# A change to a kernel

A Trainium2 kernel in raw Bass. Each change is traced through the code before it is run; then its result is given, and at the end why.

## The inputs

From the reference program:

~~~python
D_MODEL = 2048
BATCH = 1
SEQ = 256
DEPTH = 1
CHUNK = 64
RET_WIDTH = D_MODEL // 2
RET_HEADS = 8
RET_HEAD_DIM = RET_WIDTH // RET_HEADS
SSM_WIDTH = D_MODEL - RET_WIDTH
SSM_GROUP = 16
SSM_GROUPS = SSM_WIDTH // SSM_GROUP
SSM_STATE = 64
D_FF = -(-8 * D_MODEL // (3 * 256)) * 256
IN_WIDTH = 4 * RET_WIDTH + SSM_WIDTH
ROPE_BASE = 10000.0
EPS = 1e-6
kernel_name = "hybrid_retention_s5_block"
_drawn_inputs = setup_inputs
def setup_inputs(seed: int = 0) -> dict:
    key = jax.random.key(seed)
    ks = jax.random.split(key, 24)
    f32 = jnp.float32
    L = DEPTH
    def nrm(k, shape, scale):
        return jax.random.normal(k, shape, f32) * scale
    def gain(k, shape):
        return 1.0 + 0.02 * jax.random.normal(k, shape, f32)
    n = jnp.arange(SSM_STATE, dtype=f32)
    return {
        "x": nrm(ks[0], (BATCH, SEQ, D_MODEL), 1.0),
        "norm_mix_g": gain(ks[1], (L, D_MODEL)),
        "w_in": nrm(ks[2], (L, D_MODEL, IN_WIDTH), D_MODEL ** -0.5),
        "ret_gn_g": gain(ks[3], (L, RET_WIDTH)),
        "ssm_a_re": -0.5 + 0.01 * nrm(ks[4], (L, SSM_GROUPS, SSM_STATE), 1.0),
        "ssm_a_im": math.pi * n + 0.01 * nrm(ks[5], (L, SSM_GROUPS, SSM_STATE), 1.0),
        "ssm_log_dt": jax.random.uniform(ks[6], (L, SSM_GROUPS), f32, math.log(1e-3), math.log(1e-1)),
        "ssm_b_re": nrm(ks[7], (L, SSM_GROUPS, SSM_STATE, SSM_GROUP), (2 * SSM_GROUP) ** -0.5),
        "ssm_b_im": nrm(ks[8], (L, SSM_GROUPS, SSM_STATE, SSM_GROUP), (2 * SSM_GROUP) ** -0.5),
        "ssm_c_re": nrm(ks[9], (L, SSM_GROUPS, SSM_GROUP, SSM_STATE), (2 * SSM_STATE) ** -0.5),
        "ssm_c_im": nrm(ks[10], (L, SSM_GROUPS, SSM_GROUP, SSM_STATE), (2 * SSM_STATE) ** -0.5),
        "ssm_d": nrm(ks[11], (L, SSM_WIDTH), 1.0),
        "ssm_w_glu": nrm(ks[12], (L, SSM_WIDTH, SSM_WIDTH), SSM_WIDTH ** -0.5),
        "ssm_b_glu": nrm(ks[13], (L, SSM_WIDTH), 0.01),
        "ssm_out_g": gain(ks[14], (L, SSM_WIDTH)),
        "w_out": nrm(ks[15], (L, D_MODEL, D_MODEL), D_MODEL ** -0.5),
        "norm_ffn_g": gain(ks[16], (L, D_MODEL)),
        "w_gate": nrm(ks[17], (L, D_MODEL, D_FF), D_MODEL ** -0.5),
        "w_up": nrm(ks[18], (L, D_MODEL, D_FF), D_MODEL ** -0.5),
        "w_down": nrm(ks[19], (L, D_FF, D_MODEL), D_FF ** -0.5),
        "norm_final_g": gain(ks[20], (D_MODEL,)),
    }
def setup_inputs(seed=0):
    import zlib
    import numpy as np
    out = dict(_drawn_inputs(seed))
    spreads = {}
    factors = {'norm_mix_g': 2.801,
     'ret_gn_g': 54.652,
     'ssm_a_re': 200.0,
     'ssm_b_glu': 45.616,
     'ssm_out_g': 100.96,
     'norm_ffn_g': 18.974,
     'norm_final_g': 23.685,
     'ssm_a_im': 44.008,
     'ssm_log_dt': 45.848,
     'ssm_b_re': 61.48,
     'ssm_b_im': 60.192,
     'ssm_c_re': 60.696,
     'ssm_c_im': 61.384}
    for name, (base, spread) in spreads.items():
        noise = np.random.default_rng([zlib.crc32(name.encode()), seed]).standard_normal(out[name].shape)
        drawn = base * np.exp(spread * noise) if base else spread * noise
        out[name] = __import__('jax').numpy.asarray(drawn.astype(out[name].dtype))
    for name, factor in factors.items():
        out[name] = (out[name] * factor).astype(out[name].dtype)
    return out
~~~

## The kernel

This version passes the check below. Parts that the changes do not touch are left out, as marked.

~~~python
from contextlib import ExitStack
import numpy as np
import concourse.bass as bass
from concourse import mybir
P = 128
D_MODEL = 2048
SEQ = 256
TOK = SEQ // P
CHUNK = 64
HEADS = 8
HEAD_DIM = 128
RET_W = D_MODEL // 2
GROUPS, STATE, CH = 64, 64, 16
# ... lines 14 to 18 left out
LOC, NCH = 8, 32
KPAD = 2 * LOC - 1
RAW = 4
SPL = 4
CK = 2 * NCOL
GRP = KB // 2
# ... lines 25 to 41 left out
N_VEC = V_COUNT + 32
BG = 8
NB = GROUPS // BG
HALF = GROUPS // 2
HB = NB // 2
CBUF, TBUF = 3, 2
PARAM_AT = 9
# ... lines 49 to 77 stand in the diff
SIDE_FIRST = (GLU0 + 3, GLU0 + 4)
SIDE_FIRST_LOW = (GLU0 + 4,)
WARM = 4
def build(nc, A, out):
    ctx = ExitStack()
    def sb(name, shape, dt=F32):
        return ctx.enter_context(nc.sbuf_tensor(name, shape, dt))
    def overlay(*layers):
        made, size = {}, 0
        for layer in layers:
            with ExitStack() as scope:
                for name, shape, dt in layer:
                    made[name] = scope.enter_context(nc.sbuf_tensor(name, shape, dt))
                size = max(size, sum(4 * int(np.prod(s[1:])) for _, s, _ in layer))
        sb("room_" + layers[0][0][0], [P, size // 4])
        return made
    def sem(name):
        return ctx.enter_context(nc.semaphore(name))
    with ctx:
        raw = sb("raw", [P, RAW, CK])
        w_hi = sb("w_hi", [P, SPL, CK], F32R)
        w_lo = sb("w_lo", [P, SPL, CK], F32R)
        actA_hi = sb("actA_hi", [P, 8, SEQ], F32R)
        actA_lo = sb("actA_lo", [P, 8, SEQ], F32R)
        m = overlay(
# ... lines 103 to 106 left out
        m = overlay([("x2", [P, TOK, D_MODEL], F32)],
                    [("state", [P, GROUPS, NCH], F32), ("swapped", [P, GROUPS, NCH], F32)],
                    [("below_kT", [P, GROUPS, NCH], F32), ("kT", [P, HEADS, SEQ], F32)],
                    [("warm", [P, NCOL], F32)])
        x2, state, swapped, kT, warm = (m[k] for k in ("x2", "state", "swapped", "kT", "warm"))
        m = overlay([("qT", [P, HEADS, SEQ], F32)], [("u_tok", [P, TOK, 1024], F32)],
                    [("cosA", [P, HALF, NCH], F32), ("sinA", [P, HALF, NCH], F32)])
        qT, u_tok, cosA, sinA = m["qT"], m["u_tok"], m["cosA"], m["sinA"]
        ret = qT
        m = overlay([("u_loc", [P, GROUPS, NCH], F32)],
                    [("ffE_hi", [P, 4, SEQ], F32R), ("ffE_lo", [P, 4, SEQ], F32R)])
        u_loc, ffE_hi, ffE_lo = (m[k] for k in ("u_loc", "ffE_hi", "ffE_lo"))
        m = overlay(
            [("v", [P, TOK, RET_W], F32), ("sg", [P, TOK, RET_W], F32)],
            [("below_uT", [P, TOK, RET_W], F32), ("uT", [P, 8, SEQ], F32)],
            [("below_cosB", [P, TOK, RET_W], F32), ("cosB", [P, HALF, NCH], F32), ("sinB", [P, HALF, NCH], F32)],
            [("below_y1", [P, TOK, RET_W], F32), ("y1", [P, 2, LOC, HB, 2, CH], F32)],
# ... lines 124 to 128 left out
        m = overlay(
            [("b_im", [P, GROUPS, CH], F32), ("above_b_im", [P, 2, GROUPS, CH], F32), ("b_re", [P, GROUPS + 1, CH], F32),
             ("c", [P, 2, GROUPS, CH], F32), ("pr", [P, LOC + 1, GROUPS], F32), ("pi", [P, LOC + 1, GROUPS], F32)],
# ... lines 132 to 137 left out
        sb("to_128", [P, 16])
        m = overlay(
            [("cl", [P, CBUF, BG, LOC + 1, CH], F32), ("k_tab", [P, TBUF, BG, P], F32),
             ("decays", [P, HALF, NCH], F32)],
            [("below_wb_t", [P, BG, LOC + 1, CH], F32), ("wb_t", [P, BG, LOC, CH], F32), ("above_wb_t", [P, P], F32),
             ("wb0", [P, BG, LOC, CH], F32), ("below_wb1", [P, P], F32),
             ("wb1", [P, BG, LOC, CH], F32), ("wb2", [P, BG, LOC, CH], F32)],
# ... lines 145 to 154 left out
        m = overlay(
            [("wbT", [P, 2, BG, P], F32)],
            [("dec", [P, 2, TOK, SEQ], F32), ("sT", [P, 2, TOK, SEQ], F32)],
        )
        wbT, dec, sT = (m[k] for k in ("wbT", "dec", "sT"))
        cl_t = sb("cl_t", [P, BG, LOC + 1, CH])
        kst = sb("kst", [P, 2, 2, KPAD * CH])
        vec = sb("vec", [P, N_VEC])
        ident = sb("ident", [P, P])
        ones = sb("ones", [P, 1])
        par = sb("par", [P, 3, GROUPS])
# ... lines 166 to 172 stand in the diff
        ss = sb("ss", [P, 5, TOK])
        ss4 = sb("ss4", [P, 2, 4, TOK])
        rstd = sb("rstd", [P, 5, TOK])
        bn = sb("bn", [P, 2 * HEADS, 6])
        mv = sb("mv", [P, 2 * HEADS, 2])
        rv = sb("rv", [P, 2 * HEADS])
        rret = sb("rret", [P, 2 * HEADS])
        ps = ctx.enter_context(nc.psum_tensor("ps", [P, 8, NCOL], F32))
        R_MIX, R_SSM, R_FFN, R_FIN = range(4)
        u_dram = nc.dram_tensor("u_scratch", (RET_W, SEQ), F32, kind="Internal").ap()
        k_dram = nc.dram_tensor("k_scratch", (NB, 2, P, KPAD * CH), F32, kind="Internal").ap()
# ... lines 184 to 186 left out
        d_u = [sem(f"d_u{i}") for i in range(2)]
        d_xtok = [sem(f"d_xtok{i}") for i in range(TOK)]
        d_b, d_c = sem("d_b"), sem("d_c")
        d_swap = [sem(f"d_swap{i}") for i in range(2)]
        d_swap_back = [sem(f"d_swap_back{i}") for i in range(2)]
        d_dec = [sem(f"d_dec{i}") for i in range(2)]
        d_ktab = [sem(f"d_ktab{i}") for i in range(TBUF)]
        d_kst = [sem(f"d_kst{i}") for i in range(2)]
        d_vec, d_par, d_rope, d_dsk, d_ident, d_xres, d_gfin, d_out = (sem(n) for n in (
            "d_vec", "d_par", "d_rope", "d_dsk", "d_ident", "d_xres", "d_gfin", "d_out"))
        names = (
            "high_done low_done pe_done xh_ready xl_ready proj_free dve_step pool_step angles_ready turn_step decays_ready scanned state_ready "
# ... lines 199 to 205 stand in the diff
        S = {n: sem(n) for n in names}
        block = ctx.enter_context(nc.Block())
        def in_col(n):
            return IN_COLS[n // GRP]
        def chunk_source(n):
            if n < GLU0:
                c, k = in_col(n), 2 * (n % GRP)
# ... lines 213 to 227 left out
        def h2(kb, part):
            if kb < 8:
                return (actA_hi, actA_lo)[part][:, kb, :]
            return (h2B_hi, h2B_lo)[part][:, kb - 8, :]
        def act_block(kb, part):
            if kb < 8:
                return (actA_hi, actA_lo)[part][:, kb, :]
            return (actB_hi, actB_lo)[part][:, kb - 8, :]
        def wide(x, k):
            return x[:, k].unsqueeze(2).to_broadcast([P, GROUPS, CH])
        def s5_group(b):
            return slice(BG * b, BG * (b + 1))
# ... lines 240 to 248 left out
        def _(sp):
            def load(n, src, turn=None):
                slot = n % RAW
                if turn is not None:
                    sp.wait_ge(S["low_done"], turn * TURN + (n - RAW + 1))
                elif n >= RAW:
                    sp.wait_ge(S["low_done"], n - RAW + 1)
                glu = turn is None and GLU0 <= n < RET0
                sp.dma_start((raw4 if glu else raw2)[:, slot], src).then_inc(d_raw[slot], 16)
            def load_decay(h):
                if h < 2:
                    sp.wait_ge(S["v_mm"], NB)
                else:
                    sp.wait_ge(S["sT_ready"], h - 1)
                sp.dma_start(dec[:, h % 2], A["decay"][h]).then_inc(d_dec[h % 2], 16)
            def before(n):
                if n < KB // 2:
                    sp.dma_start(xT[:, 2 * n:2 * n + 2], A["xT"][:, 2 * n:2 * n + 2]).then_inc(d_xT[n], 16)
                for t in range(TOK):
                    if n == 6 + 2 * t:
                        sp.dma_start(x_tok[:, t], A["x_tok"][:, t]).then_inc(d_xtok[t], 16)
                if n == 9:
                    sp.dma_start(ident[:], A["ident"]).then_inc(d_ident, 16)
                if n == 10:
                    sp.dma_start(b_re[:, 0:GROUPS], A["bc"][:, 0]).then_inc(d_b, 16)
                    sp.dma_start(b_im[:], A["bc"][:, 1]).then_inc(d_b, 16)
                if n == 13:
                    sp.dma_start(c_tab[:], A["bc"][:, 2:4]).then_inc(d_c, 16)
# ... lines 277 to 283 stand in the diff
                        load_decay(h)
                if n == GLU0 + 9:
                    sp.wait_ge(S["y1T_mm"], 4)
                    sp.wait_ge(S["score_mm"], HEADS)
                    sp.dma_start(x2[:], A["x_tok"]).then_inc(d_xres, 16)
            for n in range(LOOP0):
                before(n)
                load(n, chunk_source(n))
            sp.wait_ge(S["ret_ready"], 2)
            sp.dma_start(g_final[:], A["g_final"]).then_inc(d_gfin, 16)
            with sp.Fori(0, FG - 1) as j:
# ... lines 295 to 308 left out
            for i in range(3):
                t, h = divmod(i, 2)
                sp.wait_ge(S["fin_ready"], i + 1)
                sp.dma_start(out[:, t, 1024 * h:1024 * (h + 1)], x_gain[:, t, 1024 * h:1024 * (h + 1)]
                             ).then_inc(d_out, 16)
            sp.wait_ge(d_out, 64)
        @block.scalar
        def _(act):
            def high(n, turn=None, at=None):
# ... lines 318 to 326 left out
                nc.scalar.activation(w_hi[:, s % SPL], raw[:, s % RAW], ACT.Copy).then_inc(S["high_done"], 1)
            def xh(r):
# ... lines 329 to 331 left out
                for kb in (2 * r, 2 * r + 1):
                    nc.scalar.activation(act_block(kb, 0), xT[:, kb], ACT.Copy, scale=vec[:, V_MIX + kb:V_MIX + kb + 1]
# ... lines 334 to 337 left out
            nc.scalar.activation(half[:, 0:1], warm[:, 0:1], ACT.Copy).then_inc(S["table_ready"], 1)
            def ret_out(p):
                act.wait_ge(S["head_mm"], 2 * p + 2)
                nc.scalar.activation(ret[:, 2 * p:2 * p + 2].rearrange("p h s -> p (h s)"), ps[:, 7],
                                     ACT.Copy).then_inc(S["out_free"], 1)
# ... lines 343 to 354 left out
            def qk_evac(i):
# ... lines 356 to 359 left out
                nc.scalar.activation(dst.rearrange("p (a b) s -> p a (b s)", a=2), ps[:, 4:6], ACT.Copy
                                     ).then_inc(S["qk_free"], 1)
            def side(n):
# ... lines 363 to 369 left out
                                         accum_out=ss[:, R_MIX, t:t + 1]).then_inc(S["ss_ready"], 1)
                if n == 16:
                    act.wait_ge(d_c, 16)
                    for x, scale in ((0, vec[:, V_SGN + 1:V_SGN + 2]), (1, -1.0)):
                        c_flat = c_tab[:, x].rearrange("p g c -> p (g c)")
                        nc.scalar.activation(c_flat, c_flat, ACT.Copy, scale=scale).then_inc(S["c_ready"], 1)
                if n == 8:
# ... lines 377 to 383 stand in the diff
                    if gi == 0:
                        act.wait_ge(S["rstd_mix_ready"], 1)
                    act.wait_ge(S["pe_done"], GRP * (gi + 1))
                    for t in range(TOK):
                        src = ps[:, 2 * (gi % 2) + t]
                        scale = rstd[:, R_MIX, t:t + 1]
                        half_ = (c % 2) * NCOL
                        if c >= 8:
                            dst, func = u_tok[:, t, half_:half_ + NCOL], ACT.Copy
                        elif c >= 6:
                            dst, func = sg[:, t, half_:half_ + NCOL], ACT.Silu
                        elif c >= 4:
                            dst, func = v[:, t, half_:half_ + NCOL], ACT.Copy
                        else:
                            dst, func = qs[:, t], ACT.Copy
                            if gi == 4 and t == 0:
                                act.wait_ge(S["wb_ready"], NB)
                            if t == 0 and gi > 4:
                                act.wait_ge(S["qr_ready"], gi - 4)
                        if gi == 8 and t == 0:
                            act.wait_ge(S["y1T_mm"], 4)
                        nc.scalar.activation(dst, src, func, scale=scale).then_inc(S["proj_free"], 1)
                for h in range(2):
                    if n == U_TR[h] + 4:
                        act.wait_ge(S["uT_mm"], h + 1)
                        nc.scalar.activation(uT[:, 4 * h:4 * h + 4].rearrange("p (a b) s -> p a (b s)", a=2),
                                             ps[:, 4:6], ACT.Copy).then_inc(S["u_copied"], 1)
                for b in range(NB):
                    if n == WB_AT[b]:
                        if b == 0:
                            act.wait_ge(d_b, 32)
                        if b >= 3:
                            act.wait_ge(S["wb_mm"], b - 2)
                        nc.scalar.activation(wb[b % 3][:, :, 0], b_re[:, s5_group(b)], ACT.Copy
                                             ).then_inc(S["wb0_ready"], 1)
                    if n == TR_AT[b] + 4:
                        act.wait_ge(S["wb_mm"], b + 1)
                        if b >= 2:
# ... lines 422 to 434 stand in the diff
                            act.wait_ge(S["const_ready"], 1)
                        if b >= 2:
                            act.wait_ge(d_kst[b % 2], 16 * (b // 2))
                        nc.scalar.activation(kst_w[:, b % 2, :, LOC - 1:], ps[:, 6, 0:2 * P]
                                             .rearrange("p (h d c) -> p h d c", h=2, c=CH), ACT.Copy
                                             ).then_inc(S["kpsum_free"], 1)
                    if n == Y_AT[b] + 4:
                        act.wait_ge(S["y_mm"], b + 1)
                        if b == 0:
                            act.wait_ge(S["state_ready"], 2)
                        nc.scalar.activation(y1[:, b // HB, :, b % HB].rearrange("p j a c -> p a j c"),
                                             ps[:, Y_BANK[b], 0:2 * P].rearrange("p (a j c) -> p a j c", a=2, j=LOC),
                                             ACT.Gelu_apprx_tanh).then_inc(S["y1_ready"], 1)
                for h in range(2):
                    if n == TURN_AT[h]:
                        turn_tables(h)
                    if n == DECAYS_AT[h]:
# ... lines 452 to 456 left out
                        nc.scalar.activation(decays[:, :, 1:], scr[:, 0, HALF * h:HALF * (h + 1)].unsqueeze(2)
                                             .to_broadcast([P, HALF, NCH - 1]), ACT.Copy
                                             ).then_inc(S["decays_ready"], 1)
                for i in range(4):
                    if n == QK_TR[i] + 4:
                        qk_evac(i)
                    if n == HEAD_AT[2 * i + 1] + 4:
                        ret_out(i)
                    if n == Y1T_OUT[i]:
                        y1T_out(i)
                for h in range(2):
                    if n == Y1T_AT[h]:
                        act.wait_ge(S["y1T_ready"], 2 * h + 2)
                        act.wait_ge(S["y_mm"], NB)
                        nc.scalar.activation(y1T_parts[h][0][:], y1T[:, 4 * h:4 * h + 4], ACT.Copy
                                             ).then_inc(S["y1T_hi_ready"], 1)
# ... lines 473 to 483 left out
            def y1T_out(r):
                h, part = divmod(r, 2)
                act.wait_ge(S["y1T_mm"], r + 1)
                if r == 0:
                    act.wait_ge(S["cl_ready"], NB)
                dst = y1T[:, 4 * h:4 * h + 4].rearrange("p q (j k) -> p j q k", j=LOC)
                nc.scalar.activation(dst[:, 4 * part:4 * part + 4].rearrange("p j q k -> p q j k"),
                                     ps[:, (7, 6)[h]].rearrange("p (j q k) -> p q j k", j=4, q=4), ACT.Copy
                                     ).then_inc(S["y1T_ready"], 1)
            def glu_pair(p):
                act.wait_ge(S["pe_done"], GLU0 + GLU_END[p])
                for j in range(2):
                    c8 = 2 * p + j
                    nc.scalar.activation(zT[:, c8], ps[:, 2 * (p % 2) + j, 0:SEQ], ACT.Sigmoid,
                                         bias=vec[:, V_BGLU + c8:V_BGLU + c8 + 1]).then_inc(S["sig_ready"], 1)
            def glu_half(q):
# ... lines 500 to 502 left out
                for c in range(4):
                    c8 = 4 * q + c
                    nc.scalar.activation(actB_hi[:, c8], zT[:, c8], ACT.Copy,
                                         scale=vec[:, V_OUTG + c8:V_OUTG + c8 + 1]).then_inc(S["ssm_hi"], 1)
            def ret_high(q):
                for p in (2 * q, 2 * q + 1):
                    act.wait_ge(S["retT_mm"], p + 1)
                    for h in range(2):
                        nc.scalar.activation(actA_hi[:, 2 * p + h], ps[:, 4 + p, SEQ * h:SEQ * (h + 1)], ACT.Copy,
                                             scale=vec[:, V_RETG + 2 * p + h:V_RETG + 2 * p + h + 1]
                                             ).then_inc(S["ret_hi"], 1)
            def h2_high(c):
                act.wait_ge(S["h2_mm"], c + 1)
                for k in range(4):
                    kb = 4 * c + k
                    src = ps[:, 4 + 2 * (c % 2) + k // 2, SEQ * (k % 2):SEQ * (k % 2 + 1)]
                    nc.scalar.activation(h2(kb, 0), src, ACT.Copy, scale=vec[:, V_FFN + kb:V_FFN + kb + 1]
# ... lines 520 to 542 left out
            def ffT_high(count):
                act.wait_ge(S["ffT_mm"], count)
                nc.scalar.activation(ffT_hi[:].rearrange("p (a b) s -> p a (b s)", a=2), ps[:, 4:6], ACT.Copy
# ... lines 546 to 550 left out
            def turn(j, last=False):
                for c in range(SPL, TURN + SPL):
# ... lines 553 to 556 left out
                    if last and c == 2 * GRP + 8:
                        act.wait_ge(S["ffT_mm"], FG)
                        nc.scalar.activation(ffE_hi[:].rearrange("p (a b) s -> p a (b s)", a=2), ps[:, 0:2], ACT.Copy
# ... lines 560 to 575 left out
            nc.scalar.activation(x_gain[:, 1, 1024:2048], x_gain[:, 1, 1024:2048], ACT.Copy, scale=rstd[:, R_FIN, 1:2]
# ... lines 577 to 580 left out
        def _(dve):
            steps = [0]
            def link(ins):
                steps[0] += 1
                ins.then_inc(S["dve_step"], 1)
# ... lines 586 to 613 left out
            def angles():
# ... lines 615 to 623 left out
                link(ts(scr[:, 11], scr[:, 10], LOC / (2 * np.pi), None, ALU.mult))
# ... lines 625 to 658 left out
            def s5_powers(done):
# ... lines 660 to 663 left out
                tr = cl_t[:].rearrange("p g d c -> p (g d c)")[:, 0:4 * GROUPS].rearrange("p (a g) -> p a g", a=4)
                ti = cl_t[:].rearrange("p g d c -> p (g d c)")[:, 4 * GROUPS:8 * GROUPS].rearrange(
                    "p (a g) -> p a g", a=4)
                complex_mul(pr[:, done + 1:2 * done + 1], pi[:, done + 1:2 * done + 1],
                            pr[:, 1:done + 1], pi[:, 1:done + 1], times(pr, done, done), times(pi, done, done),
                            tr[:, 0:done], ti[:, 0:done])
# ... lines 670 to 674 left out
            def of_groups(x, b, n):
                return x[:, s5_group(b)].unsqueeze(2).to_broadcast([P, BG, n, CH])
            def of_powers(x, b, first, n):
                return x[:, first:first + n, s5_group(b)].rearrange("p d g -> p g d").unsqueeze(3).to_broadcast(
                    [P, BG, n, CH])
            def wb_table(b):
# ... lines 681 to 687 left out
                tt(o, of_groups(b_re, b, LOC - 1), of_powers(pr, b, 1, LOC - 1), ALU.mult)
                link(tt(t, of_groups(b_im, b, LOC - 1), of_powers(pi, b, 1, LOC - 1), ALU.mult))
                tt(o, o, t, ALU.add).then_inc(S["wb_ready"], 1)
            def input_factors():
                p_r, p_i = pr[:], pi[:]
                t = cl_t[:].rearrange("p g d c -> p (g d c)").rearrange("p (x d g) -> p x d g", x=2, g=GROUPS)
                def every(x):
                    return scr[:, x].unsqueeze(1).to_broadcast([P, LOC + 1, GROUPS])
# ... lines 696 to 701 left out
            def angle_table(h):
# ... lines 703 to 707 left out
                link(tt(c[:], scr[:, 2, HALF * h:HALF * (h + 1)].unsqueeze(2).to_broadcast([P, HALF, NCH]),
                        vec[:, V_COUNT:V_COUNT + NCH].unsqueeze(1).to_broadcast([P, HALF, NCH]), ALU.mult))
                link(ts(flat(s[:]), flat(c[:]), MAGIC, None, ALU.add))
                stt(flat(c[:]), flat(s[:]), -MAGIC, flat(c[:]), ALU.add, ALU.subtract).then_inc(S["angles_ready"], 1)
            def scan_states(h):
                dve.wait_ge(d_swap[h], 32)
# ... lines 714 to 731 left out
            def cl_table(b):
# ... lines 733 to 737 left out
                if b == 2:
                    dve.wait_ge(S["wb_mm"], NB)
                if b >= CBUF:
                    dve.wait_ge(S["y_mm"], b - CBUF + 1)
                tt(o, of_groups(c_tab[:, 0], b, LOC + 1), of_powers(pr, b, 0, LOC + 1), ALU.mult)
                link(tt(cl_t[:], of_groups(c_tab[:, 1], b, LOC + 1), of_powers(pi, b, 0, LOC + 1), ALU.mult))
                tt(o, o, cl_t[:], ALU.add).then_inc(S["cl_ready"], 1)
            def rotate(i):
                if i == 0:
                    dve.wait_ge(d_rope, 16)
                dve.wait_ge(S["proj_free"], 2 * (4 + i) + 2)
                if i:
                    dve.wait_ge(S["qk_mm"], i)
                four = [P, 4, HEAD_DIM]
                x = [qs[:, t].rearrange("p (h d) -> p h d", h=4) for t in range(TOK)]
                y = [qr[:, t].rearrange("p (h d) -> p h d", h=4) for t in range(TOK)]
                for t in range(TOK):
                    last = tt(y[t], x[t], rope[:, t, 0].unsqueeze(1).to_broadcast(four), ALU.mult)
                for t in range(TOK):
                    for a in range(2):
                        lo_, hi_ = slice(64 * a, 64 * a + 64), slice(64 * (1 - a), 64 * (1 - a) + 64)
                        last = tt(rot[:, t].rearrange("p (h d) -> p h d", h=4)[:, :, lo_], x[t][:, :, hi_],
                                  rope[:, t, 1, lo_].unsqueeze(1).to_broadcast([P, 4, 64]), ALU.mult)
# ... lines 761 to 769 left out
            def head_stats(p):
                dve.wait_ge(S["out_free"], p + 1)
                last = None
                for k in range(4 * p, 4 * p + 4):
                    last = nc.vector.bn_stats(bn[:, k], ret[:, k // 2, P * (k % 2):P * (k % 2 + 1)])
                link(last)
                for k in range(4 * p, 4 * p + 4):
                    last = nc.vector.bn_aggr(mv[:, k], bn[:, k])
                if p % 2:
                    last.then_inc(S["bn_ready"], 1)
            def normalise(q):
                dve.wait_ge(S["rret_ready"], q + 1)
                for h in range(4 * q, 4 * q + 4):
                    for t in range(TOK):
                        g = sg[:, t, P * h:P * (h + 1)]
                        last = ts(g, g, rret[:, 2 * h + t:2 * h + t + 1], None, ALU.mult)
                link(last)
                for h in range(4 * q, 4 * q + 4):
                    for t in range(TOK):
                        o = ret[:, h, P * t:P * (t + 1)]
                        last = stt(o, o, mv[:, 2 * h + t, 0:1], sg[:, t, P * h:P * (h + 1)], ALU.subtract, ALU.mult)
                last.then_inc(S["ret_ready"], 1)
            def y1_low(q):
                dve.wait_ge(S["y1T_hi_ready"], q + 1)
                hi, lo = y1T_parts[q]
                tt(lo[:], y1T[:, 4 * q:4 * q + 4], hi[:].bitcast(F32), ALU.subtract).then_inc(S["y1T_lo_ready"], 1)
            def glu_half(q):
                dve.wait_ge(S["sig_ready"], 4 * q + 4)
# ... lines 798 to 803 left out
            def ret_low(q):
                for p in (2 * q, 2 * q + 1):
                    dve.wait_ge(S["ret_hi"], 2 * p + 2)
                    for h in range(2):
                        gain_low(actA_lo[:, 2 * p + h], ps[:, 4 + p, SEQ * h:SEQ * (h + 1)], V_RETG + 2 * p + h,
                                 actA_hi[:, 2 * p + h]).then_inc(S["ret_lo"], 1)
# ... lines 810 to 849 left out
            def side(n):
# ... lines 851 to 860 left out
                for h in range(2):
                    if n == ANGLE_AT[h]:
                        angle_table(h)
                    if n == SCAN_AT[h]:
                        scan_states(h)
                    if n == BACK_AT[h]:
# ... lines 867 to 869 left out
                for b in range(NB):
                    if n == WB_AT[b]:
                        wb_table(b)
                    if n == CL_AT[b]:
                        cl_table(b)
                    if n == K_AT[b] + 4:
                        dve.wait_ge(S["kpsum_free"], b + 1)
                        diag = kst_w[:, b % 2, :, LOC - 1]
# ... lines 878 to 887 left out
                for q in range(2):
                    if n == Y1T_AT[q]:
                        y1_low(q)
                    if n == NORM_AT[q]:
# ... lines 892 to 969 left out
        def _(pool):
            steps = [0]
            def link(ins):
                steps[0] += 1
                ins.then_inc(S["pool_step"], 1)
# ... lines 975 to 982 left out
            nc.gpsimd.memset(kst_w[:, 0, :, 0:LOC - 1], 0.0)
            nc.gpsimd.memset(kst_w[:, 1, :, 0:LOC - 1], 0.0).then_inc(S["const_ready"], 1)
# ... lines 985 to 994 left out
            nc.gpsimd.memset(state[:, :, 0], 0.0).then_inc(S["zero_ready"], 1)
            def u_local(h):
# ... lines 997 to 1001 left out
                for i in range(LOC):
                    pool.dma_start(u_loc[i * CH:(i + 1) * CH, groups],
                                   u_dram.rearrange("(g c) (i k) -> i c g k", c=CH, k=NCH)[LOC - 1 - i, :, groups]
                                   ).then_inc(d_u[h], 16)
            def swap(h, signal):
                x, y = state_half(h)
                for a in range(2):
                    pool.dma_start(y[STATE * a:STATE * (a + 1)], x[STATE * (1 - a):STATE * (2 - a)]
                                   ).then_inc(signal[h], 16)
# ... lines 1011 to 1013 left out
            def load_k(b):
                pool.wait_ge(d_kst[b % 2], 16 * (b // 2 + 1))
                if b == 0:
                    pool.wait_ge(S["wb_mm"], NB)
                if b >= TBUF:
                    pool.wait_ge(S["y_mm"], b - TBUF + 1)
                for i in range(LOC):
                    pool.dma_start(k_tab[i * CH:(i + 1) * CH, b % TBUF],
                                   k_dram[b].rearrange("h (q r) w -> r (h q) w", r=2 * CH)[0:CH, :, i * CH:i * CH + P]
                                   ).then_inc(d_ktab[b % TBUF], 16)
            for h in range(2):
                u_local(h)
            pool.wait_ge(S["v_free"], HB)
            swap(0, d_swap)
            pool.wait_ge(S["scanned"], 1)
            swap(0, d_swap_back)
            pool.wait_ge(S["v_free"], NB)
            swap(1, d_swap)
            store_k(0)
            load_k(0)
            store_k(1)
            pool.wait_ge(S["scanned"], 2)
            swap(1, d_swap_back)
            load_k(1)
            for b in range(2, 6):
                store_k(b)
                load_k(b)
            for q in range(2):
                if q == 0:
                    for b in range(6, NB):
                        store_k(b)
                        load_k(b)
                pool.wait_ge(S["bn_ready"], q + 1)
                at = slice(8 * q, 8 * q + 8)
                link(ts(rv[:, at], mv[:, at, 1], 1.0, EPS, ALU.mult, ALU.add))
                rsqrt(rret[:, at], rv[:, at], S["rret_ready"], 8)
# ... lines 1050 to 1066 left out
        def _(pe):
            mm, tr = nc.tensor.matmul, nc.tensor.transpose
            def three(o, x_hi, x_lo, h, l, first, last):
                mm(o, x_hi, h, start=first, stop=False)
                mm(o, x_hi, l, start=False, stop=False)
                return mm(o, x_lo, h, start=False, stop=last)
            def column_chunk(n, s, blocks, banks, first, last):
                for k in range(2):
                    at = slice(NCOL * k, NCOL * (k + 1))
                    hi, lo = blocks[k]
                    for t in range(TOK):
                        tok = slice(P * t, P * (t + 1))
                        ins = three(ps[:, banks + t], hi[:, tok], lo[:, tok], w_hi[:, s, at], w_lo[:, s, at],
                                    first and k == 0, last and k == 1)
                        if 2 * k + t == 3:
                            ins.then_inc(S["pe_done"], 1)
# ... lines 1083 to 1092 left out
            def u_transposes(h):
                pe.wait_ge(S["proj_free"], 2 * h + 2)
# ... lines 1095 to 1097 left out
                else:
                    pe.wait_ge(S["wbT_ready"], sum(t < U_TR[1] for t in TR_AT))
                for blk in range(4 * h, 4 * h + 4):
                    for t in range(TOK):
                        at = (blk % 2) * SEQ + t * P
                        ins = tr(ps[:, 4 + blk // 2 % 2, at:at + P], u_tok[:, t, P * blk:P * (blk + 1)], ident[:])
                ins.then_inc(S["uT_mm"], 1)
            def wb_transposes(b, part):
                if part == 1:
# ... lines 1107 to 1109 left out
                    if b:
                        pe.wait_ge(S["wbT_ready"], b)
                for g in range(4 * (part - 1), 4 * part):
                    ins = tr(ps[:, 4 + g // 4, P * (g % 4):P * (g % 4 + 1)],
                             wb[b % 3][:, g].rearrange("p d c -> p (d c)"), ident[:])
                if part == 2:
                    ins.then_inc(S["wb_mm"], 1)
            def k_tables(b):
                pe.wait_ge(S["cl_ready"], b + 1)
                if b == 0:
                    pe.wait_ge(S["b_pad_ready"], 1)
                else:
                    pe.wait_ge(S["kpsum_free"], b)
                for g in range(BG):
                    h, q = divmod(g, 4)
                    gg = BG * b + g
                    ins = mm(ps[32 * q:32 * q + 32, 6, P * h:P * (h + 1)],
# ... lines 1127 to 1144 stand in the diff
                    pe.wait_ge(S["wbT_ready"], NB)
                else:
                    pe.wait_ge(S["qk_free"], i)
                if i == 2:
                    pe.wait_ge(S["sT_ready"], 4)
                for h in range(4):
                    for t in range(TOK):
                        at = (h % 2) * SEQ + t * P
                        ins = tr(ps[:, 4 + h // 2, at:at + P], qr[:, t, P * h:P * (h + 1)], ident[:])
                ins.then_inc(S["qk_mm"], 1)
            def score(h):
# ... lines 1156 to 1159 left out
                for a in range(TOK):
                    ins = mm(ps[:, 4 + h % 2, SEQ * a:SEQ * (a + 1)], kT[:, h, P * a:P * (a + 1)], qT[:, h],
                             start=True, stop=True)
                ins.then_inc(S["score_mm"], 1)
            def head(h):
                pe.wait_ge(S["sT_ready"], h + 1)
                if h == 0:
                    pe.wait_ge(S["proj_free"], 8)
                    pe.wait_ge(S["y1_ready"], sum(bank == 7 for bank in Y_BANK))
                elif h % 2 == 0:
                    pe.wait_ge(S["out_free"], h // 2)
                    if h == 4:
                        pe.wait_ge(S["y1T_ready"], 2)
                for t in range(TOK):
                    at = (h % 2) * SEQ + t * P
                    for a in range(TOK):
                        ins = mm(ps[:, 7, at:at + P], sT[:, h % 2, a, P * t:P * (t + 1)],
                                 v[:, a, P * h:P * (h + 1)], start=(a == 0), stop=(a == TOK - 1))
                ins.then_inc(S["head_mm"], 1)
            def y_batch(b):
                pe.wait_ge(S["state_ready"], b // HB + 1)
                pe.wait_ge(d_ktab[b % TBUF], 16 * LOC * (b // TBUF + 1))
                if b:
                    pe.wait_ge(S["y1_ready"], b)
                else:
                    pe.wait_ge(S["v_free"], NB)
                if Y_BANK[b] == 6:
                    pe.wait_ge(S["kpsum_free"], NB)
                for a in range(2):
                    at = slice(P * a, P * (a + 1))
                    for q in range(4):
                        mm(ps[32 * q:32 * q + 32, Y_BANK[b], at], u_loc[:, BG * b + 4 * a + q],
                           k_tab[:, b % TBUF, 4 * a + q], start=True, stop=False)
                    for q in range(4):
                        ins = mm(ps[32 * q:32 * q + 32, Y_BANK[b], at], state[:, BG * b + 4 * a + q],
                                 cl[:, b % CBUF, 4 * a + q, 1:].rearrange("p d c -> p (d c)"),
                                 start=False, stop=True)
                ins.then_inc(S["y_mm"], 1)
            def y1_transposes(r):
                h, part = divmod(r, 2)
                pe.wait_ge(S["y1_ready"], HB * (h + 1))
                if r == 0:
                    pe.wait_ge(S["out_free"], 2)
                if part:
                    pe.wait_ge(S["y1T_ready"], r)
                for i in range(4):
                    ins = tr(ps[:, (7, 6)[h], P * i:P * (i + 1)],
                             y1[:, h, 4 * part + i].rearrange("p b a c -> p (b a c)"), ident[:])
                ins.then_inc(S["y1T_mm"], 1)
            def ret_transposes(q):
                pe.wait_ge(S["ret_ready"], q + 1)
                if q:
                    pe.wait_ge(S["y1T_ready"], 4)
# ... lines 1213 to 1215 left out
                for p in (2 * q, 2 * q + 1):
                    for h in range(2):
                        for t in range(TOK):
                            at = SEQ * h + P * t
                            ins = tr(ps[:, 4 + p, at:at + P], ret[:, 2 * p + h, P * t:P * (t + 1)], ident[:])
                    ins.then_inc(S["retT_mm"], 1)
            def channel_squares(part):
                if part == 0:
                    pe.wait_ge(S["const_ready"], 1)
                    pe.wait_ge(S["sqT_ready"], 2)
                    pe.wait_ge(S["ret_lo"], 4)
                t, half_ = divmod(part, 2)
                for k in range(4 * half_, 4 * half_ + 4):
                    ins = mm(ps[:, 4, t:t + 1], sqT[:, k, P * t:P * (t + 1)], ones[:], start=(k == 0), stop=(k == 7))
                if part == 3:
                    ins.then_inc(S["ssq_mm"], 1)
            def h2_transposes(c):
# ... lines 1233 to 1237 left out
                for k in range(4):
                    for t in range(TOK):
                        at = (k % 2) * SEQ + t * P
                        col = P * (4 * c + k)
                        ins = tr(ps[:, 4 + 2 * (c % 2) + k // 2, at:at + P], x2[:, t, col:col + P], ident[:])
                ins.then_inc(S["h2_mm"], 1)
            def ff_transposes(count, bank=4):
                pe.wait_ge(S["ff_ready"], count)
                for k in range(4):
                    for t in range(TOK):
                        at = (k % 2) * SEQ + t * P
                        ins = tr(ps[:, bank + k // 2, at:at + P], ff_act[:, t, P * k:P * (k + 1)], ident[:])
                ins.then_inc(S["ffT_mm"], 1)
            def beside(n, part):
# ... lines 1252 to 1263 stand in the diff
                for h in range(2):
                    if n == U_TR[h]:
                        u_transposes(h)
                for i in range(4):
                    if n == QK_TR[i]:
                        qk_transposes(i)
                for h in range(HEADS):
                    if n == HEAD_AT[h]:
# ... lines 1272 to 1274 left out
                for r in range(4):
                    if n == Y1T_MM[r]:
# ... lines 1277 to 1284 left out
            for _ in range(WARM):
                mm(ps[:, 7], warm[:, 0:P], warm[:], start=True, stop=True)
            for n in range(N_IN):
# ... lines 1288 to 1290 left out
                if i == 0 and gi >= 2:
                    pe.wait_ge(S["proj_free"], 2 * gi - 2)
# ... lines 1293 to 1295 left out
            for n in range(GLU0, RET0):
                pair, half_ = GLU_ORDER[n - GLU0]
                if half_ == 0:
                    if pair < 2:
                        pe.wait_ge(S["proj_free"], 18 + 2 * pair)
                    else:
                        pe.wait_ge(S["sig_ready"], 2 * (pair - 1))
                pe.wait_ge(S["y1T_lo_ready"], 1 + half_)
                ready(n)
                for k in range(4):
                    hi, lo = (x[:, k] for x in y1T_parts[half_])
                    for j in range(2):
# ... lines 1308 to 1310 left out
                        mm(o, w_hi[:, n % SPL, at], hi, start=first, stop=False)
                        mm(o, w_hi[:, n % SPL, at], lo, start=False, stop=False)
                        ins = mm(o, w_lo[:, n % SPL, at], hi, start=False, stop=last)
                ins.then_inc(S["pe_done"], 1)
                side(n)
            for n in range(RET0, FFN0):
                idx, i = divmod(n - RET0, 4)
                c, part = idx % 4, idx // 4
                if i == 0 and idx >= 2:
                    pe.wait_ge(S["cols_added"], idx - 1)
                if part == 0 and i == 0 and c < 2:
                    pe.wait_ge(S["sig_ready"], 6 + 2 * c)
                if part == 0 and c == 0:
                    pe.wait_ge(S["ret_lo"], 2 * i + 2)
                if part == 1 and c == 0 and i == 0:
                    pe.wait_ge(S["ssm_lo"], 8)
                ready(n)
                column_chunk(n, n % SPL, act_pair(8 * part + 2 * i), 2 * (c % 2), i == 0, i == 3)
# ... lines 1329 to 1340 left out
            def turn(j, final=False):
                for c in range(TURN):
                    part, i = divmod(c, GRP)
# ... lines 1344 to 1350 left out
                    if part < 2:
                        column_chunk(None, c % SPL, h2_pair(2 * i), 2 * part, i == 0, i == GRP - 1)
# ... lines 1353 to 1377 left out
            for t in range(TOK):
                tok = slice(P * t, P * (t + 1))
                for k in range(4):
                    s, at = (GRP - 2 + k // 2) % SPL, slice(NCOL * (k % 2), NCOL * (k % 2 + 1))
                    ins = three(ps[:, 4 + t], ffE_hi[:, k, tok], ffE_lo[:, k, tok], w_hi[:, s, at], w_lo[:, s, at],
                                k == 0, k == 3)
                ins.then_inc(S["last_mm"], 1)
SSM_ORDER = np.arange(RET_W).reshape(2, 8, 4, CH).transpose(0, 2, 1, 3).reshape(-1)
def _time_order():
    return (LOC * np.arange(NCH)[None, :] + np.arange(LOC)[:, None]).reshape(-1)
def _constants():
# ... lines 1389 to 1395 left out
    decay = np.where(seen, np.exp(log_g[:, None, None] * dist), 0.0) * HEAD_DIM ** -0.5
    decay = decay.reshape(HEADS, TOK, P, SEQ).transpose(0, 2, 1, 3)
    hd = HEAD_DIM // 2
    freqs = f32(10000.0) ** (-np.arange(hd, dtype=f32) / f32(hd))
    ang = (time.astype(f32)[:, None] * freqs[None, :]).astype(np.float64)
    rope = np.stack([np.concatenate([np.cos(ang)] * 2, 1), np.concatenate([-np.sin(ang), np.sin(ang)], 1)], 1)
    rope = rope.reshape(TOK, P, 2, HEAD_DIM).transpose(1, 0, 2, 3)
# ... lines 1403 to 1406 left out
    return [np.ascontiguousarray(a, dtype=f32) for a in (decay, rope, eye16, np.eye(P), sign)]
def kernel(**inputs):
# ... lines 1409 to 1411 left out
    decay, rope, eye16, ident, sign = _constants()
    x = a["x"][0].reshape(NCH, LOC, D_MODEL).transpose(1, 0, 2).reshape(SEQ, D_MODEL)
# ... lines 1414 to 1423 left out
    arrays = {
        "xT": x.T.reshape(KB, P, SEQ).transpose(1, 0, 2),
        "x_tok": x.reshape(TOK, P, D_MODEL).transpose(1, 0, 2),
        "vec": np.concatenate([cols("norm_mix_g"), cols("norm_ffn_g"), cols("ssm_b_glu"), cols("ssm_out_g"),
                               cols("ret_gn_g"), sign, -sign, -6.283185 * sign,
                               np.broadcast_to(np.arange(NCH, dtype=np.float32), (P, NCH))], 1),
# ... lines 1430 to 1435 left out
        "decay": decay, "rope": rope, "eye16": eye16, "ident": ident,
# ... lines 1437 to 1446 left out
    y = r.results[0]["out"].transpose(1, 0, 2).reshape(LOC, NCH, D_MODEL).transpose(1, 0, 2)
    return np.ascontiguousarray(y).reshape(1, SEQ, D_MODEL)
~~~

## The check

Each version is built for the chip and then run in the instruction-level simulator with its race detector on. The run must end, and the outputs must be finite and agree with the reference within bounds. A version can fail by a data race, a semaphore race, a deadlock, NaN or inf, wrong values, a read of memory that it has not written, or a refusal by the build. The simulator fills memory that was never written with NaN and refuses most reads of bytes that still belong to an earlier tile. The race detector takes semaphore waits and drains, with what follows from them, as order. Queue order serves between TensorE's matmuls and transposes, except in the row-tile case below; on another engine it does not order a compute instruction's write after an earlier compute instruction's read, whatever the distance. It also counts as data races, when nothing orders them, two engines on one PSUM bank and 32-partition quadrant, reads included; two matmuls from different row tiles of one tiling mode into one bank and quadrant; and two Pool instructions in which different Q7 cores both read or both write the same 16 partitions, the cores being counted from each operand's start partition. A wait on an engine's compute instruction covers its earlier compute instructions. Most reads of SBUF or PSUM bytes last written under another tensor's name are refused, padding included.

## Change 1, to the kernel above

~~~diff
--- before.py
+++ after.py
@@ -49,29 +49,30 @@
 U_TR = (12, 19)
 WB_AT = (13, 15, 18, 20, 22, 24, 26, 28)
 TR_AT = (15, 17, 21, 23, 25, 27, 29, 31)
-V_AT = (21, 22, 24, 26, 28, 30, 32, 34)
+V_AT = (21, 23, 25, 27, 29, 31, 33, 35)
+LAST_V_AT = V_AT[-1] + 2
 ANGLE_AT = (23, 27)
 TURN_AT = (26, 30)
-DECAYS_AT = (28, 36)
+DECAYS_AT = (28, 38)
 FACTOR_AT = 29
-SCAN_AT = (31, 39)
-BACK_AT = (35, 43)
-CL_AT = (29, 31, 34, 43, 46, 48, 55, 59)
-K_AT = (31, 34, 37, 45, 48, 50, 57, 61)
-Y_AT = (41, 44, 46, 53, 56, 58, 65, 69)
+SCAN_AT = (33, 42)
+BACK_AT = (37, 45)
+CL_AT = (29, 31, 34, 44, 47, 50, 56, 60)
+K_AT = (31, 34, 37, 46, 49, 52, 58, 62)
+Y_AT = (42, 45, 47, 54, 57, 60, 66, 70)
 Y_BANK = (7, 7, 7, 7, 7, 7, 6, 6)
 QK_AT = tuple(GRP * (gi + 1) + 3 for gi in (4, 5, 6, 7))
 QK_TR = (45, 53, 65, 69)
 SCORE_AT = (58, 58, 61, 62, 72, 72, 75, 76)
 DECAY_AT = (62, 62, 65, 66, 76, 76, 79, 80)
 DECAY_LOAD = (55, 55, 65, 66, 70, 71, 80, 81)
-HEAD_AT = (61, 62, 65, 66, 75, 76, 78, 79)
+HEAD_AT = (62, 63, 65, 66, 75, 76, 78, 79)
 STATS_AT = (67, 71, 81, 83)
 NORM_AT = (79, 85)
 RET_TR = (83, 85)
-SG_DUE = 4 + GRP - 1 + 8 * GRP + 4
-Y1T_MM = (70, 72, 73, 75)
-Y1T_OUT = (74, 76, 77, 79)
+SG_DUE = 4 + GRP - 1 + 8 * GRP + 5
+Y1T_MM = (70, 72, 74, 76)
+Y1T_OUT = (74, 76, 78, 80)
 Y1T_AT = (79, 84)
 GLU_ORDER = ((0, 0), (1, 0), (0, 1), (1, 1), (2, 0), (2, 1), (3, 0), (3, 1))
 GLU_END = (3, 4, 6, 8)
@@ -166,7 +167,8 @@
         dsk = sb("dsk", [P, GROUPS // 4])
         eye16 = sb("eye16", [P, CH])
         dtmp = sb("dtmp", [P, GROUPS // 4, CH])
-        rope = sb("rope", [P, TOK, 2, HEAD_DIM])
+        m = overlay([("rope", [P, TOK, 2, HEAD_DIM], F32)], [("vt", [P, 2, P], F32)])
+        rope, vt = m["rope"], m["vt"]
         scr = sb("scr", [P, 14, GROUPS])
         e_tile = sb("e_tile", [P, GROUPS])[:]
         half = sb("half", [P, 2 * HEADS])
@@ -199,7 +201,7 @@
             "const_ready warm_ready table_ready c_ready ss_ready rstd_mix_ready rstd_ssm_ready rstd_ffn_ready rstd_fin_ready dt_ready trig_in_ready "
             "trig_ready pow_ready uT_mm u_copied cl_ready wb_ready wb0_ready wb_mm k_mm wbT_ready "
             "kpsum_free kst_ready r8_ready b_pad_ready v_mm v_free qr_ready qk_mm qk_free score_mm sT_ready head_mm out_free "
-            "bn_ready rret_ready ret_ready retT_mm ret_hi ret_lo y_mm y1_ready zero_ready y1T_mm y1T_ready y1T_hi_ready y1T_lo_ready sig_ready "
+            "bn_ready rret_ready ret_ready retT_mm ret_hi ret_lo y_mm y1_ready zero_ready vt_ready vT_mm y1T_mm y1T_ready y1T_hi_ready y1T_lo_ready sig_ready "
             "zT_ready sqT_ready ssm_hi ssm_lo ssq_mm ssq_ready cols_added last_added h2_mm h2_hi h2_lo x2_sq silu_ready ff_ready "
             "ffT_mm ffT_hi_ready ffT_lo_ready fin_sq gain_done fin_ready fin1_ready last_mm"
         ).split()
@@ -277,7 +279,8 @@
                 if n == 14:
                     sp.dma_start(dsk[:], A["dsk"]).then_inc(d_dsk, 16)
                     sp.dma_start(eye16[:], A["eye16"]).then_inc(d_dsk, 16)
-                if n == 20:
+                if n == LAST_V_AT + 4:
+                    sp.wait_ge(S["vT_mm"], NB)
                     sp.dma_start(rope[:], A["rope"]).then_inc(d_rope, 16)
                 for h in range(HEADS):
                     if n == DECAY_LOAD[h]:
@@ -377,7 +380,7 @@
                     act.wait_ge(S["trig_in_ready"], 1)
                     nc.scalar.activation(scr[:, 6], scr[:, 4], ACT.Sin).then_inc(S["trig_ready"], 1)
                     nc.scalar.activation(scr[:, 7], scr[:, 4], ACT.Sin, scale=0.5).then_inc(S["trig_ready"], 1)
-                evac = (n - 4 - (GRP - 1)) // GRP if r == 0 and n != SG_DUE - 4 else 8 if n == SG_DUE else -1
+                evac = (n - 4 - (GRP - 1)) // GRP if r == 0 and n != SG_DUE - 5 else 8 if n == SG_DUE else -1
                 if 0 <= evac < len(IN_COLS):
                     gi = evac
                     c = IN_COLS[gi]
@@ -422,13 +425,19 @@
                             act.wait_ge(S["v_mm"], b - 1)
                         nc.scalar.activation(wbT[:, b % 2].rearrange("p (a g) s -> p a (g s)", a=2), ps[:, 4:6],
                                              ACT.Copy).then_inc(S["wbT_ready"], 1)
-                    if n == V_AT[b] + 4:
-                        act.wait_ge(S["v_mm"], b + 1)
+                    if n == (V_AT + (LAST_V_AT,))[b + 1] + 4:
+                        act.wait_ge(S["vT_mm"], b + 1)
                         if b == 0:
                             act.wait_ge(S["zero_ready"], 1)
                         nc.scalar.activation(state[:, s5_group(b), 1:],
-                                             ps[:, 7, 0:NCH * BG].rearrange("p (g k) -> p g k", g=BG)[:, :, 0:NCH - 1],
+                                             ps[:, 7, 2 * P:4 * P].rearrange("p (g k) -> p g k", g=BG)[:, :, 0:NCH - 1],
                                              ACT.Copy).then_inc(S["v_free"], 1)
+                    if n == V_AT[b] + 4:
+                        act.wait_ge(S["v_mm"], b + 1)
+                        if b:
+                            act.wait_ge(S["vT_mm"], b)
+                        nc.scalar.activation(vt[:], ps[:, 7, 0:2 * P].rearrange("p (a s) -> p a s", a=2), ACT.Copy
+                                             ).then_inc(S["vt_ready"], 1)
                     if n == K_AT[b] + 4:
                         act.wait_ge(S["k_mm"], b + 1)
                         if b == 0:
@@ -1127,18 +1136,24 @@
                              b_re[:, gg:gg + 2].rearrange("p a c -> p (a c)"),
                              cl[:, b % CBUF, g, 0:LOC].rearrange("p d c -> p (d c)"), start=True, stop=True)
                 ins.then_inc(S["k_mm"], 1)
-            def chunk_inputs(b, part):
-                if part == 0:
-                    pe.wait_ge(S["wbT_ready"], b + 1)
-                    if b % HB == 0:
-                        pe.wait_ge(d_u[b // HB], 16 * LOC)
-                    if b:
-                        pe.wait_ge(S["v_free"], b)
-                for g in (2 * part, 2 * part + 1):
-                    ins = mm(ps[:, 7, NCH * g:NCH * (g + 1)], wbT[:, b % 2, g], u_loc[:, BG * b + g],
-                             start=True, stop=True)
-                if part == 3:
-                    ins.then_inc(S["v_mm"], 1)
+            def inputs_back(b):
+                pe.wait_ge(S["vt_ready"], b + 1)
+                for a in range(2):
+                    ins = tr(ps[:, 7, P * (2 + a):P * (3 + a)], vt[:, a], ident[:])
+                ins.then_inc(S["vT_mm"], 1)
+            def chunk_inputs(b):
+                pe.wait_ge(S["wbT_ready"], b + 1)
+                if b % HB == 0:
+                    pe.wait_ge(d_u[b // HB], 16 * LOC)
+                if b >= 2:
+                    pe.wait_ge(S["v_free"], b - 1)
+                if b:
+                    inputs_back(b - 1)
+                for a in range(2):
+                    for q in range(4):
+                        ins = mm(ps[32 * q:32 * q + 32, 7, P * a:P * (a + 1)], u_loc[:, BG * b + 4 * a + q],
+                                 wbT[:, b % 2, 4 * a + q], start=True, stop=True)
+                ins.then_inc(S["v_mm"], 1)
             def qk_transposes(i):
                 pe.wait_ge(S["qr_ready"], i + 1)
                 if i == 0:
@@ -1252,12 +1267,14 @@
                 for b in range(NB):
                     if n == TR_AT[b] and part in (1, 2):
                         wb_transposes(b, part)
-                    if n == V_AT[b]:
-                        chunk_inputs(b, part)
+                    if n == V_AT[b] and part == 0:
+                        chunk_inputs(b)
                     if n == K_AT[b] and part == 0:
                         k_tables(b)
                     if n == Y_AT[b] and part == 0:
                         y_batch(b)
+                if n == LAST_V_AT and part == 0:
+                    inputs_back(NB - 1)
                 if n == RET0 + 6:
                     channel_squares(part)
             def side(n):
~~~

### Trace

1. Hunks in order.
 - Constants: `V_AT` becomes 21, 23, ..., 35. `LAST_V_AT` is 37. The decay, scan, swap-back, cl, k, y, head, `SG_DUE` and `Y1T` positions shift.
 - SBUF: `rope` (512 floats per partition) is overlaid with `vt` (256 floats).
 - Semaphores: `vt_ready` and `vT_mm` are added.
 - SP: the `rope` load moves from n = 20 to n = 41, behind `vT_mm` >= 8.
 - ACT: the exclusion at `SG_DUE - 4` becomes `SG_DUE - 5`. The state evacuation reads bank 7 columns 256–511, and a new copy goes from bank 7 columns 0–255 to `vt`.
 - PE: `chunk_inputs` swaps its operands. `inputs_back` transposes `vt` into bank 7. The calls are in `beside`, part 0.

2. Are the values the same? The new matmul has stationary `u_loc[:, g]` (128 × 32) and moving `wbT[:, b % 2, g]` (128 × 128). It gives [32 chunks, 128 states] at partitions 32q. With a = 1, q = 2 that is group 6, at partitions 64–95 and columns 128–255. `inputs_back` transposes `vt[:, 1]`, so group 6, chunk k lands in column 256 + 128 + 64 + k = 256 + 32·6 + k. The evacuation's `"p (g k) -> p g k", g=BG` over columns 256–511 reads exactly that. The values agree with the old layout.

3. Are the operands legal? The outputs start at partitions 0, 32, 64 and 96, the column-tile starts that the Trainium skill's TensorE page names. Every contraction uses 128 partitions, so there are no differing row tiles. All matmuls are `start=True, stop=True`, so clearing written-bits in bank 7 breaks no open sum. The transposes are fp32 into fp32 with `ident` fp32, loaded at n = 9 and already used by earlier transposes.

4. PE and ACT on bank 7, first trips.
 - PE at 21: `chunk_inputs(0)` writes columns 0–255, `v_mm` = 1.
 - ACT at 25: waits `v_mm` >= 1, copies to `vt`, `vt_ready` = 1.
 - PE at 23: `inputs_back(0)` waits `vt_ready` >= 1, writes columns 256–511, `vT_mm` = 1; then `chunk_inputs(1)` writes columns 0–255, `v_mm` = 2.
 - ACT at 27: iteration b = 0 waits `vT_mm` >= 1 and reads columns 256–511; iteration b = 1 waits `v_mm` >= 2 and refills `vt`.
 The earlier read of columns 0–255 is ordered before both PE writes by `vt_ready`.

5. Can the ACT read at 27 meet the matmuls of `chunk_inputs(1)`? They share bank 7 and all quadrants, and the PSUM page counts a same-bank pair as a collision even at disjoint columns. The `vT_mm` increment sits on the transpose, before those matmuls, so that wait alone does not cover them. The `v_mm` >= 2 wait comes one iteration later.

6. Another order must close step 5. ACT's `high(27)` overwrites `w_hi[:, 27 % SPL]`, slot 3, which PE read in chunk 23. Reusing that slot requires chunk 23 to be done, `pe_done` >= 24. Chunk 23's `pe_done` is on its last matmul (`2 * k + t == 3`), and part 0 of `beside(23, ...)` is placed among the parts of that chunk, before its end. The wait inside `high` is left out, and so is the loop calling `high` and `side`. The printed `SIDE_FIRST = (GLU0 + 3, GLU0 + 4)` names the steps where the side work goes first, so elsewhere it follows `high(n)`. With ten 512-wide projection columns of GRP = 8 chunks, `GLU0` is 80, so 27 to 41 are ordinary steps. The order then covers `chunk_inputs(1)`.

7. Middle and last trips. Before `chunk_inputs(4)` at 29, PE waits `v_free` >= 3, so the read of batch 2 is over before `inputs_back(3)` overwrites columns 256–511. ACT's step 33 reads batch 3 after `high(33)` has required chunk 29. For the last trip `inputs_back(7)` at 37 waits only `vt_ready` >= 8, but that ACT copy at 39 follows the state read of batch 6 in the same engine, and the wait covers it. ACT at 41 reads batch 7; the next PE use of bank 7 is `y_batch(0)`, which waits `v_free` >= 8.

8. Is `vt` itself safe? Rewriting it for batch b waits `vT_mm` >= b, so the transposes have read it. The `rope` DMA waits `vT_mm` >= 8, which implies all eight `vt` writes and reads are over. The DMA fills all of `rope`, and `rotate(0)` at 43 waits `d_rope` >= 16. No read crosses names. `vt[:]` is fully written, as the eight 32-partition blocks cover all 128 partitions and 256 columns.

9. Deadlock? `high(n)` needs `pe_done` >= n − 3.
 - PE at 23 waits for ACT's 25, which needs `pe_done` 22.
 - PE at 25 needs `v_free` 1 and `vt_ready` 2 from ACT's 27, which needs `pe_done` 24.
 - PE at 37 needs ACT's 39, which needs 36.
 - SP at 41 waits for PE at 37, whose chunk data came from loads already issued; ACT's 39 needs raw 39, issued earlier.
 All are satisfiable. `wbT` for batch 4 at ACT 29 waits `v_mm` >= 3, produced at PE 25 after ACT's 27, and that holds too.

10. State swaps. `scan_states(0)` at 33 needs the first swap, behind `v_free` >= 4, which ACT gives at step 33; ACT there needs chunk 29 only. `scan_states(1)` at 42 needs `v_free` 8, from ACT's 41. Pool then stores and loads k 0, and `y_batch(0)` at 42 can run. `load_k(1)` waits `scanned` >= 2 from DVE's 42, before `y_batch(1)` at 45. None of these closes a cycle.

11. Retuned tables. `cl_table(3)` at 44 waits `y_mm` >= 1, produced at 42; tables 4 to 7 at 47, 50, 56, 60 wait on batches at 45, 47, 54, 57. `k_tables(4)` at 49 needs ACT's 50, which needs `pe_done` 47. `head(0)` at 62 needs `y1_ready` 6 from ACT's 64, which needs 61. The Y1T transposes at 74 and 76 need ACT's 74 and 78, needing 71 and 75. `SG_DUE` is 80 and `SG_DUE - 5` is 75 = 8·8 + 11, so group 8 is evacuated once, and PE's chunk 80 waits for it with ACT needing 77 and `y1T_mm` 4.

12. Weighing. The layout, `vt` reuse, `rope` overlay and waits close on printed lines. The riskiest access is ACT's state read of bank 7 beside the following `chunk_inputs`. It is closed by the `w_hi` slot reuse before the side work, whose wait is not printed but which `SIDE_FIRST` supports. The forecast is a pass; a PSUM collision is the remaining doubt.

Verdict before the run: it passes the check (chance of passing: 75 in 100).

### Result

The version deadlocked.

~~~text
DeadlockException: Deadlock detected!
simulate(): machine quiescent with 15 timeline(s) still parked — deadlock:
  Core 0: PL waits for ACT, ACT waits for PL.
  The program has branches, so an instruction said to be still to come may never run.
  Core 0: PL is stuck at I-2665 (DMACopy, kernel.py:1018): v_free (Sem177) is 7 and must be >= 8. ACT I-843 (Activation, kernel.py:432) would add 1, but comes 1 instruction after I-841, where ACT is stuck.
  Core 0: ACT is stuck at I-841 (Activation, kernel.py:447): d_kst0 (Sem128) is 0 and must be >= 16. PL I-2668 (DMACopy, kernel.py:1022) would add 16, but comes 2 instructions after I-2665, where PL is stuck; 3 more instructions would add to it.
  Core 0: DVE is stuck at I-1878 (Tenso
~~~

## Trying a fix

Pool holds at `pool.wait_ge(S["v_free"], NB)`, with 7 of 8, before `swap(1, d_swap)`; `store_k(0)` is queued behind it. ACT is at I-841, the `kst_w` copy, waiting `d_kst0` >= 16, which that store must supply. The DVE line is cut. In ACT step 41 the loop over `b` meets b = 2 first: `K_AT[2] + 4` = 41 waits for store 0. The eighth `v_free` belongs to b = 7, where `LAST_V_AT + 4` = 41 too. Formerly it came at 34 + 4 = 38. The change's `V_AT` and `LAST_V_AT` moved it, while `K_AT[2]` stayed 37. With Pool's order kept, the eighth state copy must precede the third k copy. Moving `K_AT[2]` to 38 does this, keeping Pool's order and swaps; later k copies, from 50 on, already follow it.

~~~diff
--- before.py
+++ after.py
@@ -59,5 +59,5 @@
 BACK_AT = (37, 45)
 CL_AT = (29, 31, 34, 44, 47, 50, 56, 60)
-K_AT = (31, 34, 37, 46, 49, 52, 58, 62)
+K_AT = (31, 34, 38, 46, 49, 52, 58, 62)
 Y_AT = (42, 45, 47, 54, 57, 60, 66, 70)
 Y_BANK = (7, 7, 7, 7, 7, 7, 6, 6)
~~~

ACT now gives `v_free` 8 in step 41 and waits for `d_kst0` in step 42, so Pool can swap and store batch 0. `k_tables(2)` at 38 needs `kpsum_free` 2 from ACT's 38, which likely needs only `pe_done` 35. DVE's diagonal work moves to 42, after `scan_states(1)`, whose swap no longer depends on it. `k_tables(3)` at 46 still follows. A bank 7 collision hidden by the deadlock remains the main doubt. Chance of passing: 83 in 100.

The patched version read memory that it had not written, or went out of bounds.

~~~text
RuntimeError: Attempt to read data for sbuf tensor sg (id: 34) accessed memory that's potentially conflicting with
  - y1 (line 91, 
~~~

### A second try, on top of the first

The first fault is gone; another one that it hid now shows. The message, cut after `y1 (line 91,`, says that a read of `sg` met bytes still last written as `y1`; the reader is cut off, likely `normalise(0)` on DVE. Both tiles lie above 2048 floats in one overlay. At step 79 DVE runs `y1_low(0)`, waiting `y1T_hi_ready` >= 1, then `normalise(0)`, which itself waits only `rret_ready`. Formerly `SG_DUE` was 4 + 7 + 64 + 4 = 79, and ACT's copy into `sg` preceded the step-79 signal. The change's 5 makes it 80, after that signal. A repair must order each half of `sg` before its reader. `proj_free` 18 covers column group 8, 20 group 9. A wait in `normalise` mends both halves without relying on positions.

~~~diff
--- before.py
+++ after.py
@@ -789,4 +789,5 @@
             def normalise(q):
                 dve.wait_ge(S["rret_ready"], q + 1)
+                dve.wait_ge(S["proj_free"], 18 + 2 * q)
                 for h in range(4 * q, 4 * q + 4):
                     for t in range(TOK):
~~~

Every projection copy adds one to `proj_free`, two per group in order, so 18 and 20 mean the two halves of `sg` are written. DVE's step 79 now waits for ACT's step 80. That needs `y1T_mm` 4 from PE's step 76 and likely `pe_done` 77; neither appears to need DVE's step 79. Raw chunk 80 needs low part 76 and, for the decay load ahead of it on SP, `sT_ready` 5. The main doubt is a left-out wait or a later hidden fault. Chance of passing: 84 in 100.

The patched version passed the check.

The pass confirms both causes: the later k copy ends the cycle, and the `proj_free` wait supplies the lost order on `sg`, though no run tested the wait alone (nor was the patched version run on a chip). "Mends both halves" is too wide: `y1_low(1)` at 84 still covered the second, copied at 83, so `proj_free` 20 only makes that explicit. The first try's "no longer depends on it" is wrong: the swap that `scan_states(1)` waits for never hung on DVE's third diagonal work; it hung on ACT's third k copy. The `pe_done` counts guess at left-out lines, and `IN_COLS`, which assigns the halves of `sg` to groups 8 and 9, is left out too.

## Why change 1 failed

A wait cannot be met when its increment lies behind it on its own engine's queue, even by way of another engine; this follows from the code and the message. The Trainium skill's page on PSUM calls the ScalarE queue strict FIFO, so a chip would hang too (not run there). The three steps between the two tasks were the old protection. The second fault's rule: a signal does not cover what its engine issues after it.

The trace in hindsight. Step 10 went wrong: "`y_batch(0)` at 42 can run" and "None of these closes a cycle". It gave Pool's order rightly but took `v_free` 8 "from ACT's 41" without listing what else ACT does at 41 ahead of it. Step 9 checked DMA, PE and `pe_done` waits but never the `d_kst` wait. The printed `K_AT`, the ascending `b` loop and Pool's printed order of calls show the cycle.

Step 11 checked that group 8 is evacuated once, but not who reads it; the second run showed that gap as the conflict on `sg`, and the `proj_free` wait closed it. Step 12's "close on printed lines" was thus too strong. Its remaining doubt, a collision in bank 7, did not come about: the patched version passed with those accesses unchanged.

To carry over. When a retiming moves a semaphore's increment into or past a step that holds a wait on the same engine, list that engine's tasks in emitted order and follow the wait through the other queue's call order. Also look for consumers that were ordered only through another signal, later on the producer's queue, which the moved work may no longer precede.
